# A change to a kernel

A Trainium2 kernel in Tile for eight cores. Each change is traced through the code before it is run; then its result is given, and at the end why.

## The inputs

From the reference program:

~~~python
D_MODEL = 1024
BATCH = 1
SEQ = 2048
DEPTH = 1
GRID_W = 64
CTX_LEN = 256
MLA_HEADS = 8
MLA_NOPE = 64
MLA_ROPE = 32
MLA_V = 64
Q_LORA = 256
KV_LORA = 128
MLA_WIDTH = MLA_HEADS * MLA_V
NA_HEADS = 8
NA_DIM = 64
NA_KR = 8
NA_KC = 16
NA_WIDTH = NA_HEADS * NA_DIM
ROPE_THETA = 10000.0
Q_BLOCK = 128
EPS = 1e-6
KV_SPLITS = (KV_LORA, MLA_ROPE, NA_WIDTH, NA_WIDTH)
Q_SPLITS = (Q_LORA, MLA_WIDTH, NA_WIDTH, NA_WIDTH, D_MODEL, D_MODEL)
KV_COLS = KV_LORA + MLA_ROPE + 2 * NA_WIDTH
IN_WIDTH = KV_COLS + Q_LORA + MLA_WIDTH + 2 * NA_WIDTH + 2 * D_MODEL
kernel_name = "hybrid_mla_natten_gated_dit_layer"
_drawn_inputs = setup_float32
def setup_float32(seed: int = 0) -> dict:
    key = jax.random.key(0)
    ks = jax.random.split(key, 20)
    n = jax.random.normal
    D = D_MODEL
    return {
        "x": n(ks[0], (BATCH, SEQ, D), jnp.float32),
        "c": n(ks[1], (BATCH, D), jnp.float32),
        "ctx": n(ks[2], (BATCH, CTX_LEN, D), jnp.float32),
        "c_ctx": n(ks[3], (D,), jnp.float32),
        "w_mod": n(ks[4], (DEPTH, D, 3 * D), jnp.float32) * (0.5 * D ** -0.5),
        "b_mod": n(ks[5], (DEPTH, 3 * D), jnp.float32) * 0.01,
        "norm_g": 1.0 + 0.05 * n(ks[6], (DEPTH, D), jnp.float32),
        "w_in": n(ks[7], (DEPTH, D, IN_WIDTH), jnp.float32) * D ** -0.5,
        "g_cq": 1.0 + 0.05 * n(ks[8], (DEPTH, Q_LORA), jnp.float32),
        "w_uq": n(ks[9], (DEPTH, Q_LORA, MLA_HEADS * (MLA_NOPE + MLA_ROPE)), jnp.float32) * Q_LORA ** -0.5,
        "g_ckv": 1.0 + 0.05 * n(ks[10], (DEPTH, KV_LORA), jnp.float32),
        "w_ukv": n(ks[11], (DEPTH, KV_LORA, MLA_HEADS * (MLA_NOPE + MLA_V)), jnp.float32) * KV_LORA ** -0.5,
        "rpb": 0.02 * n(ks[12], (DEPTH, NA_HEADS, 2 * NA_KR - 1, 2 * NA_KC - 1), jnp.float32),
        "w_oa": n(ks[13], (DEPTH, MLA_WIDTH, D), jnp.float32) * MLA_WIDTH ** -0.5,
        "w_ob": n(ks[14], (DEPTH, NA_WIDTH, D), jnp.float32) * NA_WIDTH ** -0.5,
        "w_out": n(ks[15], (DEPTH, D, D), jnp.float32) * D ** -0.5,
        "final_g": 1.0 + 0.05 * n(ks[16], (D,), jnp.float32),
    }
def setup_float32(seed=0):
    import zlib
    import numpy as np
    out = dict(_drawn_inputs(seed))
    spreads = {}
    factors = {'ctx': 6.11,
     'c_ctx': 2.781,
     'b_mod': 8.0,
     'norm_g': 8.0,
     'g_cq': 8.0,
     'w_uq': 6.605,
     'g_ckv': 8.0,
     'rpb': 64.0}
    for name, (base, spread) in spreads.items():
        noise = np.random.default_rng([zlib.crc32(name.encode()), seed]).standard_normal(out[name].shape)
        drawn = base * np.exp(spread * noise) if base else spread * noise
        out[name] = __import__('jax').numpy.asarray(drawn.astype(out[name].dtype))
    for name, factor in factors.items():
        out[name] = (out[name] * factor).astype(out[name].dtype)
    return out
def setup_inputs():
    return {k: jnp.asarray(v).astype(jnp.bfloat16) for k, v in setup_float32(0).items()}
~~~

## The kernel

This version passes the check below.

~~~python
import contextlib
import ml_dtypes
import numpy as np
import concourse.bass as bass
import concourse.tile as tile
from concourse import mybir
from concourse.libnrt import PhysicalAddress, get_dma_mask_from_physical, logical_to_physical_core_id
F32, F16, BF = mybir.dt.float32, mybir.dt.float16, mybir.dt.bfloat16
AX = mybir.AxisListType
OP = mybir.AluOpType
AF = mybir.ActivationFunctionType
G8 = [list(range(8))]
ALL = ("core_a", "core_b", "hbm")
NEG = -1.0e30
C_CKV, C_KB, C_VB, C_CQ, C_ZA, C_QB, C_ZB, C_GA, C_GB = 0, 160, 672, 1184, 1440, 1952, 2464, 2976, 4000
def input_shard_spec():
    return {
        "x": (None, ALL, None),
        "ctx": (None, ALL, None),
        "w_mod": (None, None, ALL),
        "b_mod": (None, ALL),
        "rpb": (None, ALL, None, None),
    }
def to_rank0(logical, node):
    src = logical_to_physical_core_id(logical, node, trn_type="TRN2")
    dst = logical_to_physical_core_id(logical - logical % 8, node, trn_type="TRN2")
    return PhysicalAddress.from_phys(dst), get_dma_mask_from_physical(src, dst)
def rope_tables():
    kt = np.zeros((8, 64, 288), np.float32)
    qt = np.zeros((8, 128, 2, 256), np.float32)
    freqs = 10000.0 ** (-np.arange(8, dtype=np.float64) / 8)
    sc = 96.0 ** -0.5
    for r in range(8):
        t = r * 256 + np.arange(256)
        pos = np.stack([t // 64, t % 64])
        for p in range(32):
            h, b, j = p // 16, (p % 16) // 8, p % 8
            ang = (pos[h].astype(np.float32) * np.float32(freqs[j])).astype(np.float64)
            c, s = np.cos(ang), np.sin(ang) * (-1.0 if b == 0 else 1.0)
            kt[r, p, :256], kt[r, 32 + p, :256] = c, s
            kt[r, p, 256:] = 1.0
            for g in range(4):
                qt[r, g * 32 + p, 0], qt[r, g * 32 + p, 1] = c * sc, s * sc
    return kt, qt
def toeplitz_selector():
    e = np.zeros((32, 64, 64), np.float32)
    for kc in range(64):
        for w in range(64):
            o = kc - w + 15
            if 0 <= o < 31:
                e[o, kc, w] = 1.0
    return e
def column_mask():
    w = np.arange(64)
    c0 = np.clip(w - 8, 0, 48)
    kc = np.arange(64)
    ok = (kc[None, :] >= c0[:, None]) & (kc[None, :] < c0[:, None] + 16)
    return np.where(ok, 0.0, NEG).astype(np.float32)
def kernel(tc: tile.TileContext, ins: dict, outs: list) -> None:
    nc = tc.nc
    pid = nc.sync.partition_id()
    rk_np, rq_np = rope_tables()
    ropek_d = nc.inline_tensor(rk_np, name="rope_k")
    ropeq_d = nc.inline_tensor(rq_np, name="rope_q")
    sel_d = nc.inline_tensor(toeplitz_selector().astype(ml_dtypes.bfloat16), name="toep_sel")
    mask_d = nc.inline_tensor(column_mask(), name="col_mask")
    id16_d = nc.inline_tensor(np.eye(128, dtype=np.float16), name="ident16")
    idbf_d = nc.inline_tensor(np.eye(128).astype(ml_dtypes.bfloat16), name="identbf")
    w_in = ins["w_in"][0].rearrange("(k p) c -> p k c", p=128)
    def weave(*streams):
        units = []
        for si, (lst, lo, hi) in enumerate(streams):
            n = len(lst)
            units += [(lo + (hi - lo) * (i + 0.5) / n, si, i, f) for i, f in enumerate(lst)]
        for u in sorted(units, key=lambda u: u[:3]):
            u[3]()
    with contextlib.ExitStack() as es:
        ms = contextlib.ExitStack()
        EN = mybir.EngineType
        ms.enter_context(tc.manual_schedule(engines={EN.PE, EN.Pool, EN.Activation, EN.DVE}))
        cst = es.enter_context(tc.sbuf_pool(name="cst", bufs=1))
        w8 = es.enter_context(tc.sbuf_pool(name="w8", bufs=8))
        act = es.enter_context(tc.sbuf_pool(name="act", bufs=1))
        dr = es.enter_context(tc.tile_pool(name="dr", bufs=1, space=bass.MemoryType.DRAM))
        xtmp = es.enter_context(tc.sbuf_pool(name="xtmp", bufs=1))
        early = contextlib.ExitStack()
        wp = early.enter_context(tc.sbuf_pool(name="wp", bufs=1))
        tmp = wp
        ps_f = es.enter_context(tc.psum_pool(name="ps_f", bufs=5))
        ps_t = es.enter_context(tc.psum_pool(name="ps_t", bufs=2))
        ps_o = es.enter_context(tc.psum_pool(name="ps_o", bufs=1))
        def fill(shape, dt=F32):
            return ps_f.tile(shape, dt, name="f", tag="f")
        def side(shape, dt=F32):
            return ps_t.tile(shape, dt, name="st", tag="t")
        def after(dma, other):
            tc.add_manual_dep(
                dma.ins, other.ins.name,
                mybir.DependencyInfo(mybir.DependencyClass.Sync, mybir.DependencyReason.DATA), reason="DMA turn")
        turn = []
        def queued(d, dep=None):
            if dep is not None:
                after(d, dep)
            if len(turn) >= 3:
                after(d, turn[-3])
            turn.append(d)
        def loadw(name, c0, n, pool=None, dep=None):
            t = wp.tile([128, 8, n], BF, name=name) if pool is None else pool.tile([128, 8, n], BF, name="w8", tag="w8")
            for h in range(0, 8, 4):
                queued(nc.sync.dma_start(out=t[:, h : h + 4, :], in_=w_in[:, h : h + 4, c0 : c0 + n]), dep)
            return t
        sm = cst.tile([16, 128], BF, name="sm")
        sv = cst.tile([11, 128], BF, name="sv")
        sg = cst.tile([3, 128], BF, name="sg")
        idbf = cst.tile([128, 128], BF, name="idbf")
        id16 = cst.tile([128, 128], F16, name="id16")
        xt = act.tile([128, 2, 1024], BF, name="xt")
        ct = wp.tile([32, 1024], BF, name="ct")
        wm = wp.tile([128, 8, 384], BF, name="wm")
        rpbs = cst.tile([15, 31], BF, name="rpbs")
        sel = wp.tile([32, 64, 64], BF, name="sel")
        cmask = cst.tile([64, 64], F32, name="cmask")
        def row(ap):
            return ap.rearrange("(r f) -> r f", f=128)
        wmv = ins["w_mod"][0].rearrange("(k p) c -> p k c", p=128)
        epst = cst.tile([128, 1], F32, name="epst")
        nc.vector.memset(epst[:], 1e-6)
        pre = cst.tile([128, 2], F32, name="pre")
        nc.sync.dma_start(out=xt[:, 0, :], in_=ins["x"][0, 0:128, :])
        nc.scalar.dma_start(out=xt[:, 1, :], in_=ins["x"][0, 128:256, :])
        nc.gpsimd.dma_start(out=sm[0:8, :], in_=row(ins["c"][0]))
        nc.sync.dma_start(out=idbf[:], in_=idbf_d[:, :])
        nc.gpsimd.dma_start(out=sm[8:16, :], in_=row(ins["c_ctx"][:]))
        nc.scalar.dma_start(out=id16[:], in_=id16_d[:, :])
        nc.scalar.activation(pre[:, 1:2], epst[:], AF.Tanh)
        nc.sync.dma_start(out=wm[:, 0:4, :], in_=wmv[:, 0:4, :])
        nc.sync.dma_start(out=ct[:], in_=ins["ctx"][0])
        nc.sync.dma_start(out=wm[:, 4:8, :], in_=wmv[:, 4:8, :])
        nc.gpsimd.dma_start(out=sv[0:8, :], in_=row(ins["norm_g"][0]))
        nc.gpsimd.dma_start(out=sv[8:11, :], in_=row(ins["b_mod"][0]))
        nc.gpsimd.dma_start(out=sg[0:2, :], in_=row(ins["g_cq"][0]))
        nc.gpsimd.dma_start(out=sg[2:3, :], in_=row(ins["g_ckv"][0]))
        Wckv = loadw("Wckv", C_CKV, 160)
        ones_bf = cst.tile([128, 512], BF, name="ones_bf")
        nc.vector.memset(ones_bf[:], 1.0)
        ones16 = cst.tile([128, 128], F16, name="ones16")
        nc.vector.memset(ones16[:], 1.0)
        mhalf = cst.tile([128, 3], F32, name="mhalf")
        nc.vector.memset(mhalf[:], -0.5)
        ssq = cst.tile([128, 3], F32, name="ssq")
        nc.vector.memset(ssq[:], 1.0)
        qT = act.tile([128, 2048], F16, name="qT")
        kT = act.tile([128, 2048], F16, name="kT")
        kTc = act.tile([128, 256], F16, name="kTc")
        V = act.tile([128, 18, 65], BF, name="V")
        nc.vector.memset(V[:, :, 64:65], 2.0)
        rpbT = cst.tile([32, 15], BF, name="rpbT")
        nc.vector.memset(rpbT[:], 0.0)
        for t in (kTc, kT, qT):
            nc.vector.memset(t[96:128, :], 0.0)
        for t in (kTc, kT):
            nc.gpsimd.memset(t[96:97, :], 256.0)
        def warm(n):
            p = fill([128, 512])
            for i in range(n):
                nc.tensor.matmul(p[:], ones_bf[:, 0:128], ones_bf[:], start=True, stop=True)
        warm(7)
        smp = side([128, 16], BF)
        nc.tensor.transpose(smp[:], sm[:], idbf[0:16, 0:16])
        warm(4)
        junk = wp.tile([128, 1024], BF, name="junk")
        junk2 = wp.tile([128, 1024], BF, name="junk2")
        th = cst.tile([128, 16], F32, name="th")
        sil = cst.tile([128, 16], F32, name="sil")
        sch = cst.tile([128, 2, 16], F16, name="sch")
        nc.scalar.activation(junk[:], xt[:, 0, :], AF.Square, accum_out=ssq[:, 0:1])
        nc.scalar.activation(th[:], smp[:], AF.Tanh, scale=0.5)
        nc.vector.tensor_tensor_reduce(
            junk2[:], xt[:, 1, :], xt[:, 1, :], 1.0, 0.0, OP.mult, OP.add, ssq[:, 1:2])
        rstd = cst.tile([128, 3], F32, name="rstd")
        nc.vector.tensor_scalar(rstd[:, 0:2], ssq[:, 0:2], 1.0 / 1024, 1e-6, OP.mult, OP.add)
        nc.gpsimd.tensor_tensor(rstd[:, 0:2], rstd[:, 0:2], mhalf[:, 0:2], op=OP.pow)
        nc.vector.scalar_tensor_tensor(sil[:], th[:], 1.0, smp[:], OP.add, OP.mult)
        nc.vector.tensor_scalar(sch[:, 0, :], sil[:], 0.5, None, op0=OP.mult)
        nc.vector.scalar_tensor_tensor(sch[:, 1, :], sil[:], 0.5, sch[:, 0, :], OP.mult, OP.subtract)
        scv = sch[:].rearrange("p l (s k) -> p l s k", s=2)
        nc.scalar.activation(junk[0:32, :], ct[:], AF.Square, accum_out=ssq[0:32, 2:3])
        smt = cst.tile([128, 14], F32, name="smt")
        dg = cst.tile([128, 3, 128], F16, name="dg")
        mps = side([128, 3, 2, 2])
        for k in range(8):
            for j in range(3):
                nc.tensor.matmul(
                    mps[:, j, :, :], wm[:, k, j * 128 : (j + 1) * 128], scv[:, :, :, k], start=(k == 0 and j == 0),
                    stop=(k == 7), skip_group_check=True)
        svp = fill([128, 11], BF)
        nc.tensor.transpose(svp[:], sv[:], idbf[0:11, 0:11])
        rstc = cst.tile([128, 1], F32, name="rstc")
        nc.vector.tensor_scalar(rstc[:], ssq[:, 2:3], 1.0 / 1024, 1e-6, OP.mult, OP.add)
        for t in range(2):
            nc.vector.tensor_scalar(dg[:, t, :], id16[:], rstd[:, t : t + 1], None, op0=OP.mult)
        nc.vector.tensor_copy(smt[:, 0:11], svp[:])
        modl = cst.tile([128, 3, 2], F32, name="modl")
        nc.vector.tensor_reduce(modl[:], mps[:].rearrange("p j l s -> p j s l"), axis=AX.X, op=OP.add)
        nc.vector.tensor_tensor(
            modl[:], modl[:], smt[:, 8:11].unsqueeze(2).to_broadcast([128, 3, 2]), op=OP.add
        )
        ma = cst.tile([128, 8, 6], F32, name="ma")
        with tc.collective(replica_groups=G8, shared_outs=[ma[:]], sems=1) as cc:
            inc = cc.remote_dma_broadcast_einops(
                ma[:], modl[:].rearrange("p j s -> p (j s)"), remote_sem=cc.sems[0], repeat="R p c -> S p R c"
            )
            mod_sent = cc.last_trigger
            cc.wait_inc(cc.sems[0], inc, acquire=[ma[:]])
        nc.gpsimd.tensor_tensor(rstc[:], rstc[:], mhalf[:, 2:3], op=OP.pow)
        nc.vector.tensor_scalar(dg[:, 2, :], id16[:], rstc[:], None, op0=OP.mult)
        cxp = side([128, 8, 32])
        xps = []
        for k in range(0, 8, 2):
            p = fill([128, 2, 256])
            for j in range(2):
                kc = slice((k + j) * 128, (k + j + 1) * 128)
                for t in range(2):
                    nc.tensor.matmul(
                        p[:, j, t * 128 : (t + 1) * 128], xt[:, t, kc], dg[:, t, :], start=True, stop=True
                    )
                xps.append(p[:, j, :])
        for k in range(8):
            nc.tensor.matmul(cxp[:, k, :], ct[:, k * 128 : (k + 1) * 128], dg[0:32, 2, 0:32], start=True, stop=True)
        sgp = side([128, 3], BF)
        nc.tensor.transpose(sgp[:], sg[:], idbf[0:3, 0:3])
        nc.vector.tensor_copy(smt[:, 11:14], sgp[:])
        warm(4)
        mav = ma[:].rearrange("p r (j s) -> p (r j) s", s=2)
        sa = cst.tile([128, 2, 8], F32, name="sa")
        ss_ = cst.tile([128, 2, 8], F32, name="ss_")
        nc.vector.scalar_tensor_tensor(
            sa[:],
            mav[:, 8:16, :].rearrange("p k s -> p s k"),
            1.0,
            smt[:, 0:8].unsqueeze(1).to_broadcast([128, 2, 8]),
            OP.add,
            OP.mult,
        )
        nc.vector.tensor_copy(ss_[:], mav[:, 0:8, :].rearrange("p k s -> p s k"))
        hT = act.tile([128, 8, 288], F16, name="hT")
        cxs = wp.tile([128, 8, 32], F32, name="cxs")
        def evac(kk, on_dve):
            if on_dve:
                nc.vector.tensor_scalar(
                    hT[:, kk, 0:256], xps[kk], sa[:, 0, kk : kk + 1], ss_[:, 0, kk : kk + 1], OP.mult, OP.add)
            else:
                nc.scalar.activation(
                    hT[:, kk, 0:256], xps[kk], AF.Identity, scale=sa[:, 0, kk : kk + 1], bias=ss_[:, 0, kk : kk + 1])
        nc.vector.tensor_tensor(cxs[:], cxp[:], sa[:, 1, :].unsqueeze(2).to_broadcast([128, 8, 32]), op=OP.mult)
        nc.gpsimd.tensor_tensor(
            hT[:, :, 256:288], cxs[:], ss_[:, 1, :].unsqueeze(2).to_broadcast([128, 8, 32]), op=OP.add)
        for kk in range(8):
            evac(kk, kk % 2 == 1)
        nc.scalar.activation(pre[:, 0:1], epst[:], AF.Ln)
        Wcq = loadw("Wcq", C_CQ, 256, dep=mod_sent)
        rpk = wp.tile([64, 288], F32, name="rpk")
        queued(nc.sync.dma_start(
            out=rpk[:], in_=ropek_d[bass.ds(pid, 1), :, :].rearrange("o p t -> (o p) t")), mod_sent)
        Wkb = loadw("Wkb", C_KB, 512, w8, mod_sent)
        wuqs = wp.tile([128, 2, 8, 96], BF, name="wuqs")
        queued(nc.sync.dma_start(
            out=wuqs[:], in_=ins["w_uq"][0].rearrange("(k p) (h c) -> p k h c", p=128, h=8)), mod_sent)
        wukv = wp.tile([128, 8, 128], BF, name="wukv")
        queued(nc.sync.dma_start(out=wukv[:], in_=ins["w_ukv"][0].rearrange("p (h c) -> p h c", h=8)), mod_sent)
        rpq = wp.tile([128, 2, 256], F32, name="rpq")
        queued(nc.sync.dma_start(
            out=rpq[:], in_=ropeq_d[bass.ds(pid, 1), :, :, :].rearrange("o p a t -> (o p) a t")), mod_sent)
        for t, d in ((rpbs, ins["rpb"][0, 0]), (sel, sel_d[:, :, :]), (cmask, mask_d[:, :])):
            queued(nc.sync.dma_start(out=t[:], in_=d), mod_sent)
        Wqb = loadw("Wqb", C_QB, 512, w8, mod_sent)
        Wvb = loadw("Wvb", C_VB, 512, w8, mod_sent)
        wkr = wp.tile([128, 8, 64], BF, name="wkr")
        nc.gpsimd.tensor_copy(wkr[:, :, 0:32], Wckv[:, :, 128:160])
        for hh in range(2):
            for b in range(2):
                o = hh * 16 + b * 8
                i = hh * 16 + (1 - b) * 8
                nc.gpsimd.tensor_copy(wkr[:, :, 32 + o : 40 + o], Wckv[:, :, 128 + i : 136 + i])
        wuq = wp.tile([128, 2, 1024], BF, name="wuq")
        for k in range(2):
            rv_ = wuq[:, k, 512:768].rearrange("p (h c) -> p h c", h=8)
            nc.gpsimd.tensor_copy(rv_, wuqs[:, k, :, 64:96])
            pv_ = wuq[:, k, 768:1024].rearrange("p (h c) -> p h c", h=8)
            for hh in range(2):
                for b in range(2):
                    o = hh * 16 + b * 8
                    i = hh * 16 + (1 - b) * 8
                    nc.gpsimd.tensor_copy(pv_[:, :, o : o + 8], wuqs[:, k, :, 64 + i : 72 + i])
        for k in range(2):
            nc.gpsimd.tensor_copy(
                wuq[:, k, 0:512].rearrange("p (h c) -> p h c", h=8), wuqs[:, k, :, 0:64])
        def proj(out_ap, W, c0, n, ntok):
            for k in range(8):
                nc.tensor.matmul(out_ap, W[:, k, c0 : c0 + n], hT[:, k, 0:ntok], start=(k == 0), stop=(k == 7))
        kbs = wp.tile([64, 8, 288], F16, name="kbs")
        qbs = wp.tile([64, 8, 256], F16, name="qbs")
        def na_proj(W, dst, n, c):
            p = fill([128, 512])
            proj(p[:, 0:n], W, c * 128, 128, n)
            scl = 0.125 if n == 256 else 1.0
            return lambda: (
                nc.scalar.activation(dst[:, 2 * c, :], p[0:64, 0:n], AF.Copy, scale=scl),
                nc.vector.tensor_scalar(dst[:, 2 * c + 1, :], p[64:128, 0:n], scl, None, op0=OP.mult),
            )
        sq = wp.tile([128, 3, 288], BF, name="sq")
        rk = wp.tile([128, 288], F32, name="rk")
        rq = wp.tile([128, 256], F32, name="rq")
        ckn = wp.tile([128, 288], F16, name="ckn")
        cqn = wp.tile([128, 2, 256], F16, name="cqn")
        ksend = wp.tile([96, 8, 288], F16, name="ksend")
        qsend = wp.tile([96, 8, 256], F16, name="qsend")
        kr1 = wp.tile([32, 288], F32, name="kr1")
        kr2 = wp.tile([32, 288], F32, name="kr2")
        ckp, krp, cqv = fill([128, 512]), fill([128, 512]), fill([128, 2, 256])
        proj(ckp[:, 0:288], Wckv, 0, 128, 288)
        nc.scalar.activation(sq[:, 0, :], ckp[:, 0:288], AF.Square)
        for j in range(2):
            proj(cqv[:, j, :], Wcq, j * 128, 128, 256)
        nc.scalar.activation(sq[:, 1:3, 0:256], cqv[:], AF.Square)
        nrm, nrq = side([128, 512]), side([128, 512])
        nc.tensor.matmul(nrm[:, 0:288], ones_bf[:, 0:128], sq[:, 0, :], start=True, stop=True)
        nc.scalar.activation(rk[:], nrm[:, 0:288], AF.Ln, scale=1.0 / 128, bias=epst[:])
        proj(krp[0:64, 0:288], wkr, 0, 64, 288)
        for j in range(2):
            nc.tensor.matmul(nrq[:, 0:256], ones_bf[:, 0:128], sq[:, 1 + j, 0:256], start=(j == 0), stop=(j == 1))
        nc.scalar.activation(rq[:], nrq[:, 0:256], AF.Ln, scale=1.0 / 256, bias=epst[:])
        nc.scalar.activation(rk[:], rk[:], AF.Exp, scale=-0.5)
        nc.scalar.activation(rq[:], rq[:], AF.Exp, scale=-0.5)
        nc.vector.tensor_tensor(kr1[:], krp[0:32, 0:288], rpk[0:32, :], op=OP.mult)
        nc.vector.tensor_tensor(kr2[:], krp[32:64, 0:288], rpk[32:64, :], op=OP.mult)
        nc.vector.tensor_tensor(kr1[:], kr1[:], kr2[:], op=OP.add)
        nc.vector.tensor_copy(ksend[64:96, :, :], kr1[:].unsqueeze(1).to_broadcast([32, 8, 288]))
        na_proj(Wkb, kbs, 288, 0)()
        e1 = na_proj(Wkb, kbs, 288, 1)
        nc.vector.scalar_tensor_tensor(ckn[:], ckp[:, 0:288], smt[:, 13:14], rk[:], OP.mult, OP.mult)
        for j in range(2):
            nc.vector.scalar_tensor_tensor(
                cqn[:, j, :], cqv[:, j, :], smt[:, 11 + j : 12 + j], rq[:], OP.mult, OP.mult)
        e1()
        e2 = na_proj(Wkb, kbs, 288, 2)
        e2()
        na_proj(Wkb, kbs, 288, 3)()
        rpbT_p = side([31, 15], BF)
        nc.tensor.transpose(rpbT_p[:], rpbs[:], idbf[0:15, 0:15])
        nc.vector.tensor_copy(rpbT[0:31, :], rpbT_p[:])
        SCL = float(96.0 ** -0.5)
        def upq(c0):
            p = fill([128, 2, 256])
            for j in range(2):
                for k in range(2):
                    nc.tensor.matmul(
                        p[:, j, :], wuq[:, k, c0 + j * 128 : c0 + j * 128 + 128], cqn[:, k, :], start=(k == 0), stop=(k == 1))
            return p
        def upk(h):
            p = fill([128, 512])
            for e in range(2):
                nc.tensor.matmul(
                    p[e * 64 : e * 64 + 64, 0:288], wukv[:, h + e, 0:64], ckn[:], start=True, stop=True)
            nc.scalar.copy(ksend[0:64, h, :], p[0:64, 0:288])
            nc.vector.tensor_copy(ksend[0:64, h + 1, :], p[64:128, 0:288])
        q1 = wp.tile([128, 2, 256], F32, name="q1")
        q2 = wp.tile([128, 2, 256], F32, name="q2")
        for h in range(0, 4, 2):
            upk(h)
        for i, (c0, qq) in enumerate(((512, q1), (768, q2))):
            nc.vector.tensor_tensor(
                qq[:], upq(c0)[:], rpq[:, i, :].unsqueeze(1).to_broadcast([128, 2, 256]), op=OP.mult)
        qe = qsend[:].rearrange("p (c e) t -> p c e t", e=2)
        q4 = qsend[:].rearrange("p (c e) t -> p c e t", e=4)
        for c in range(2):
            pn = upq(c * 256)
            for e in range(2):
                nc.scalar.activation(
                    qe[0:64, 2 * c : 2 * c + 2, e, :], pn[e * 64 : e * 64 + 64, :, :], AF.Copy, scale=SCL)
        for e in range(4):
            es_ = slice(e * 32, e * 32 + 32)
            (nc.gpsimd if e == 0 else nc.vector).tensor_tensor(q4[64:96, :, e, :], q1[es_, :, :], q2[es_, :, :], op=OP.add)
        for h in range(4, 8, 2):
            upk(h)
        tb2 = wp.tile([128, 14, 64], BF, name="tb2")
        def toep(hf):
            bp = fill([64, 32, 16])
            for kc in range(32):
                nc.tensor.matmul(bp[:, kc, 0:15], sel[:, hf * 32 + kc, :], rpbT[:], start=True, stop=True)
            cs = slice(hf * 32, hf * 32 + 32)
            def evac_():
                for par in range(2):
                    d0 = 1 - par
                    nc.vector.tensor_tensor(
                        tb2[par * 64 : par * 64 + 64, :, cs], bp[:, :, d0 : d0 + 14].rearrange("p c d -> p d c"),
                        cmask[:, cs].unsqueeze(1).to_broadcast([64, 14, 32]), op=OP.add)
            return evac_
        bt0 = toep(0)
        with tc.collective(replica_groups=G8, shared_outs=[qT[:], kT[:], kTc[:]], sems=1) as cc:
            s = cc.sems[0]
            n = cc.remote_dma_broadcast_einops(
                kT[0:96, :].rearrange("p (r t) -> p r t", r=8), ksend[:, :, 0:256], remote_sem=s,
                rearrange="R p S t -> S p R t")
            n += cc.remote_dma_broadcast_einops(
                kTc[0:96, :].rearrange("p (r t) -> p r t", r=8), ksend[:, :, 256:288], remote_sem=s,
                rearrange="R p S t -> S p R t")
            for qd in range(4):
                n += cc.remote_dma_broadcast_einops(
                    qT[0:96, qd * 512 : (qd + 1) * 512].rearrange("p (r t) -> p r t", r=8),
                    qsend[:, :, qd * 64 : (qd + 1) * 64], remote_sem=s,
                    rearrange="R p S t -> S p R t")
            x1_sent = cc.last_trigger
            cc.wait_inc(s, n, acquire=[qT[:], kT[:], kTc[:]])
        Wza = loadw("Wza", C_ZA, 512, w8, x1_sent)
        Wzb = loadw("Wzb", C_ZB, 512, w8, x1_sent)
        Wgb = [loadw("Wgb", C_GB + j * 512, 512, w8, x1_sent) for j in range(2)]
        Wga = [loadw("Wga", C_GA, 512, w8, x1_sent)]
        vsend = wp.tile([128, 3, 8, 64], BF, name="vsend")
        vbs = wp.tile([128, 3, 8, 64], BF, name="vbs")
        def v_lat(t):
            n = 128 if t < 2 else 32
            vp = fill([128, 512])
            nc.tensor.matmul(vp[0:n, :], ckn[:, t * 128 : t * 128 + n], wukv[:, :, 64:128], start=True, stop=True)
            nc.scalar.copy(vsend[0:n, t, :, :], vp[0:n, :].rearrange("p (h f) -> p h f", h=8))
        def v_nb(t):
            vp = fill([128, 512])
            if t == 2:
                for k in range(8):
                    for j in range(4):
                        nc.tensor.matmul(
                            vp[j * 32 : j * 32 + 32, 0:128], hT[:, k, 256:288], Wvb[:, k, j * 128 : j * 128 + 128],
                            start=(k == 0), stop=(k == 7), tile_position=(0, j * 32))
                for j in range(4):
                    nc.scalar.copy(
                        vbs[0:32, 2, 2 * j : 2 * j + 2, :],
                        vp[j * 32 : j * 32 + 32, 0:128].rearrange("p (h f) -> p h f", h=2))
                return
            for k in range(8):
                nc.tensor.matmul(
                    vp[:], hT[:, k, t * 128 : t * 128 + 128], Wvb[:, k, :], start=(k == 0), stop=(k == 7))
            nc.scalar.copy(vbs[:, t, :, :], vp[:].rearrange("p (h f) -> p h f", h=8))
        for t in range(3):
            v_lat(t)
        na_proj(Wqb, qbs, 256, 0)()
        bt0()
        for c in range(1, 4):
            na_proj(Wqb, qbs, 256, c)()
        toep(1)()
        NV = [640, 512, 512, 512, 512]
        J0 = [2, 6, 4, 2, 0]
        btab = []
        def build_tables():
            for v in range(5):
                nr = NV[v] // 64
                t = cst.tile([128, NV[v] + 256], BF, name=f"btab{v}")
                nc.gpsimd.memset(t[:, NV[v] :], 0.0)
                tv = t[:, 0 : NV[v]].rearrange("p (r c) -> p r c", c=64)
                if v == 0:
                    nc.gpsimd.memset(tv[:, 8:10, :], NEG)
                    nc.gpsimd.tensor_copy(tv[:, 1:8, :], tb2[:, 3:10, :])
                    nc.gpsimd.memset(tv[64:128, 0, :], NEG)
                    nc.gpsimd.tensor_copy(tv[0:64, 0, :], tb2[0:64, 2, :])
                    nc.gpsimd.tensor_copy(tv[64:128, 8, :], tb2[64:128, 10, :])
                else:
                    nc.gpsimd.tensor_copy(tv[:, :, :], tb2[:, J0[v] : J0[v] + nr, :])
                btab.append(t)
        kbT2 = act.tile([128, 2048], F16, name="kbT")
        qbT2 = act.tile([128, 2048], F16, name="qbT")
        kbTc2 = act.tile([128, 256], F16, name="kbTc")
        kbT, qbT, kbTc = kbT2[0:64, :], qbT2[0:64, :], kbTc2[0:64, :]
        Vn = act.tile([128, 18, 64], BF, name="Vn")
        vcd = dr.tile([8, 32, 64], BF, name="vcd")
        vnd = dr.tile([8, 32, 64], BF, name="vnd")
        vv = V[:, 0:16, 0:64].rearrange("p (r a) f -> p r a f", a=2)
        vnv = Vn[:, 0:16, :].rearrange("p (r a) f -> p r a f", a=2)
        mla = {}
        mark = {}
        def s_stream(qd):
            cols = qT[:, qd * 512 : (qd + 1) * 512]
            mx = xtmp.tile([128, 4, 5], F32, name="mxa", bufs=2)
            mla[qd] = [mx, None, None]
            def main(i, o):
                s = fill([128, 512])
                nc.tensor.matmul(
                    s[:], cols[:, i * 128 : (i + 1) * 128], kT[:, o * 512 : o * 512 + 512], start=True, stop=True)
                nc.vector.tensor_reduce(mx[:, i, o : o + 1], s[:], axis=AX.X, op=OP.max)
            def ctxp(i2):
                s = fill([128, 512])
                for j in range(2):
                    i = i2 * 2 + j
                    nc.tensor.matmul(
                        s[:, j * 256 : j * 256 + 256], cols[:, i * 128 : (i + 1) * 128], kTc[:, :], start=True, stop=True)
                nc.vector.tensor_reduce(
                    mx[:, i2 * 2 : i2 * 2 + 2, 4], s[:].rearrange("p (i k) -> p i k", i=2), axis=AX.X, op=OP.max)
            us = [lambda i=i, o=o: main(i, o) for i in range(4) for o in range(4)]
            us += [lambda i2=i2: ctxp(i2) for i2 in range(2)]
            return us
        s0 = s_stream(0)
        weave((s0[:9], 0.0, 1.0), ([lambda t=t: v_nb(t) for t in range(3)], 0.0, 1.0))
        outs2 = [V[:], vcd[:], qbT, kbT, kbTc, Vn[:], vnd[:]]
        with tc.collective(replica_groups=G8, shared_outs=outs2, sems=1) as cc:
            s = cc.sems[0]
            n = cc.remote_dma_broadcast_einops(
                kbT.rearrange("p (r t) -> p r t", r=8), kbs[:, :, 0:256], remote_sem=s,
                rearrange="R p S t -> S p R t")
            n += cc.remote_dma_broadcast_einops(
                kbTc.rearrange("p (r t) -> p r t", r=8), kbs[:, :, 256:288], remote_sem=s,
                rearrange="R p S t -> S p R t")
            n += cc.remote_dma_broadcast_einops(
                qbT.rearrange("p (r t) -> p r t", r=8), qbs[:], remote_sem=s,
                rearrange="R p S t -> S p R t")
            n += cc.remote_dma_broadcast_einops(
                vv, vsend[:, 0:2, :, :], remote_sem=s, rearrange="R p a S f -> S p R a f")
            n += cc.remote_dma_broadcast_einops(
                vcd[:], vsend[0:32, 2, :, :], remote_sem=s, rearrange="R t S f -> S R t f")
            n += cc.remote_dma_broadcast_einops(
                vnv, vbs[:, 0:2, :, :], remote_sem=s, rearrange="R p a S f -> S p R a f")
            n += cc.remote_dma_broadcast_einops(
                vnd[:], vbs[0:32, 2, :, :], remote_sem=s, rearrange="R t S f -> S R t f")
            x2_sent = cc.last_trigger
            build_tables()
            cc.wait_inc(s, n, acquire=outs2)
        nc.gpsimd.dma_start(
            out=V[:, 16:18, 0:64], in_=vcd[:].rearrange("r t f -> (r t) f").rearrange("(a p) f -> p a f", p=128))
        nc.gpsimd.dma_start(
            out=Vn[:, 16:18, :], in_=vnd[:].rearrange("r t f -> (r t) f").rearrange("(a p) f -> p a f", p=128))
        for t in (qbT2, kbT2, kbTc2):
            queued(nc.sync.dma_start(out=t[64:128, :], in_=t[0:64, :]))
        early.close()
        late = es.enter_context(tc.sbuf_pool(name="late", bufs=1, reuse_waits="tile"))
        tmp = es.enter_context(tc.sbuf_pool(name="tmp", bufs=2, reuse_waits="tile"))
        Wga.append(loadw("Wga", C_GA + 512, 512, w8))
        def loadrows(ap):
            t = w8.tile([128, 4, 1024], BF, name="w8", tag="w8")
            for h in range(2):
                queued(nc.sync.dma_start(
                    out=t[:, 2 * h : 2 * h + 2, :], in_=ap[h * 256 : h * 256 + 256, :].rearrange("(k p) c -> p k c", p=128)))
            return t
        wout = [loadrows(ins["w_out"][0, j * 512 : (j + 1) * 512, :]) for j in range(2)]
        wob = loadrows(ins["w_ob"][0])
        woa = loadrows(ins["w_oa"][0])
        fg = cst.tile([128, 512], BF, name="fg")
        for h in range(2):
            queued(nc.sync.dma_start(
                out=fg[h * 64 : h * 64 + 64, :],
                in_=ins["final_g"][h * 512 : h * 512 + 512].unsqueeze(0).to_broadcast([64, 512])))
        half = cst.tile([128, 128], F32, name="half")
        for a in range(2):
            for b in range(2):
                nc.gpsimd.tensor_copy(
                    half[a * 64 : a * 64 + 64, b * 64 : b * 64 + 64], id16[a * 64 : a * 64 + 64, a * 64 : a * 64 + 64])
        szT = late.tile([128, 2, 4, 256], BF, name="szT")
        tg = late.tile([128, 2, 8, 256], F16, name="tg")
        zlate = []
        def gate_z(br, W, c):
            p = fill([128, 2, 256])
            for j in range(2):
                proj(p[:, j, :], W, (c * 2 + j) * 128, 128, 256)
            tz = tmp.tile([128, 512], F32, name="tz", bufs=1)
            pf = p[:].rearrange("p a f -> p (a f)")
            nc.scalar.activation(tz[:], pf, AF.Tanh, scale=0.5)
            zlate.append(lambda: nc.vector.scalar_tensor_tensor(
                szT[:, br, c * 2 : c * 2 + 2, :].rearrange("p a f -> p (a f)"), tz[:], 1.0, pf, OP.add, OP.mult))
        def gate_g(br, W, c):
            p = fill([128, 2, 256])
            for j in range(2):
                proj(p[:, j, :], W[c // 2], ((c % 2) * 2 + j) * 128, 128, 256)
            nc.scalar.activation(
                tg[:, br, c * 2 : c * 2 + 2, :].rearrange("p a f -> p (a f)"),
                p[:].rearrange("p a f -> p (a f)"), AF.Tanh, scale=0.5)
        gbc = cst.tile([128, 1024], F32, name="gbc")
        gd = tmp.tile([128, 8, 128], F16, name="gd", bufs=1)
        gh = cst.tile([128, 8], F32, name="gh")
        nc.gpsimd.tensor_scalar(gh[:], mav[:, 16:24, 0], 0.5, None, op0=OP.mult)
        nc.gpsimd.tensor_tensor(
            gd[:], id16[:].unsqueeze(1).to_broadcast([128, 8, 128]),
            gh[:].unsqueeze(2).to_broadcast([128, 8, 128]), op=OP.mult)
        def gate_bc(hf):
            gp = fill([128, 512])
            for j in range(4):
                nc.tensor.matmul(gp[:, j * 128 : (j + 1) * 128], ones16[:], gd[:, hf * 4 + j, :], start=True, stop=True)
            nc.scalar.copy(gbc[:, hf * 512 : hf * 512 + 512], gp[:])
        def gate_fold(i):
            hs = slice((i % 2) * 512, (i % 2) * 512 + 512)
            w = wout[i // 8][:, (i // 2) % 4, hs]
            nc.gpsimd.tensor_tensor(w, w, gbc[:, hs], op=OP.mult)
        osA = act.tile([64, 4, 8, 64], BF, name="osA")
        orA = act.tile([64, 4, 8, 64], BF, name="orA")
        osB = act.tile([128, 2, 8, 64], BF, name="osB")
        orB = act.tile([128, 2, 8, 64], BF, name="orB")
        yB = late.tile([128, 8, 256], BF, name="yB")
        na = {}
        def na_geom(i):
            R, c = i % 8, i // 8
            p_ = 2 * R + c
            var = {0: 1, 1: 2, 14: 3, 15: 4}.get(p_, 0)
            t0 = {0: 0, 1: 0, 14: 12, 15: 12}.get(p_, p_ - 2)
            return R, c, p_, var, t0, NV[var]
        def na_s(i, part):
            if part == 0:
                for e in range(2):
                    na[i + e] = [fill([128, 512]), None]
            else:
                for e in range(2):
                    na[i + e][1] = fill([128, 512])
            for e in range(2):
                R, c, p_, var, t0, nw = na_geom(i + e)
                hp = slice(e * 64, e * 64 + 64)
                q, k, kc = qbT2[hp, p_ * 128 : (p_ + 1) * 128], kbT2[hp, :], kbTc2[hp, :]
                sA, sB = na[i + e][:2]
                if part == 0:
                    nc.tensor.matmul(sA[:], q, k[:, t0 * 128 : t0 * 128 + 512], start=True, stop=True)
                    continue
                if nw > 512:
                    nc.tensor.matmul(sB[:, 0:128], q, k[:, t0 * 128 + 512 : t0 * 128 + 640], start=True, stop=True)
                nc.tensor.matmul(sB[:, nw - 512 : nw - 256], q, kc, start=True, stop=True)
            for e in range(2):
                R, c, p_, var, t0, nw = na_geom(i + e)
                n = nw + 256
                if part == 0:
                    lg = tmp.tile([128, 896], F32, name="lg", bufs=3)
                    mx = tmp.tile([128, 2], F32, name="mx", bufs=3)
                    nc.vector.tensor_tensor_reduce(
                        lg[:, 0:512], na[i + e][0][:], btab[var][:, 0:512], 1.0, -3.0e38, OP.add, OP.max, mx[:, 0:1])
                    na[i + e] += [lg, mx]
                    continue
                sA, sB, lg, mx = na[i + e]
                nc.vector.tensor_tensor_reduce(
                    lg[:, 512:n], sB[:, 0 : n - 512], btab[var][:, 512:n], 1.0, mx[:, 0:1], OP.add, OP.max, mx[:, 1:2])
                nm = tmp.tile([128, 1], F32, name="nm", bufs=3)
                nc.vector.tensor_scalar(nm[:], mx[:, 1:2], -1.0, None, op0=OP.mult)
                na[i + e] = [lg, nm]
        def na_e(i):
            n = na_geom(i)[5] + 256
            lg, nm = na[i]
            pr = tmp.tile([128, 896], BF, name="pr", bufs=3)
            rs = tmp.tile([128, 1], F32, name="rs", bufs=5)
            nc.scalar.activation(pr[:, 0:n], lg[:, 0:n], AF.Exp, bias=nm[:], accum_out=rs[:])
            na[i] = [pr, rs]
        def na_t(i):
            R, c, p_, var, t0, nw = na_geom(i)
            pr, rs = na[i]
            nt = nw // 128
            tp = fill([128, 7, 128], BF)
            for j in range(nt + 2):
                nc.tensor.transpose(tp[:, j, :], pr[:, j * 128 : (j + 1) * 128], idbf[:])
            pt = tmp.tile([128, 7, 128], BF, name="pt")
            nc.scalar.copy(pt[:, 0 : nt + 2, :], tp[:, 0 : nt + 2, :])
            na[i] = [pt, rs]
        def na_v(i):
            R, c, p_, var, t0, nw = na_geom(i)
            pt, rs = na.pop(i)
            nt = nw // 128
            on = fill([128, 64])
            for j in range(nt + 2):
                vt = t0 + j if j < nt else 16 + j - nt
                nc.tensor.matmul(on[:], pt[:, j, :], Vn[:, vt, :], start=(j == 0), stop=(j == nt + 1))
            ri = tmp.tile([128, 1], F32, name="ri")
            nc.vector.reciprocal(ri[:], rs[:])
            nc.vector.tensor_scalar(osB[:, c, R, :], on[:], ri[:], 0.5, OP.mult, OP.mult)
        def na_stream(lo, hi):
            us = []
            def unit(f, i):
                if lo <= i < hi:
                    us.append(lambda: f(i))
            for i in range(lo, hi + 4, 2):
                unit(lambda i: na_s(i, 0), i)
                unit(na_v, i - 4)
                unit(na_t, i - 2)
                unit(lambda i: na_s(i, 1), i)
                unit(na_v, i - 3)
                unit(na_t, i - 1)
                unit(na_e, i)
                unit(na_e, i + 1)
            return us
        def fin(qd):
            mx = mla[qd][0]
            m1 = tmp.tile([128, 4], F32, name="m1")
            nc.vector.tensor_reduce(m1[:], mx[:], axis=AX.X, op=OP.max)
            m16 = tmp.tile([128, 4], F16, name="m16")
            nc.vector.tensor_scalar(m16[:], m1[:], -1.0 / 256, None, op0=OP.mult)
            mt = fill([128, 512])
            for i in range(4):
                nc.tensor.matmul(
                    mt[:, i * 128 : (i + 1) * 128], m16[:, i : i + 1].to_broadcast([128, 128]), id16[:],
                    start=True, stop=True)
            nc.vector.tensor_copy(qT[96:97, qd * 512 : (qd + 1) * 512], mt[96:97, :])
        def t_stream(qd):
            cols = qT[:, qd * 512 : (qd + 1) * 512]
            st_ = {}
            def score(kt):
                st = side([128, 512])
                lk = kT[:, kt * 128 : (kt + 1) * 128] if kt < 16 else kTc[:, (kt - 16) * 128 : (kt - 15) * 128]
                nc.tensor.matmul(st[:], lk, cols, start=True, stop=True)
                pt = tmp.tile([128, 512], BF, name="pta", bufs=4)
                nc.scalar.activation(pt[:], st[:], AF.Exp)
                st_[kt] = pt
            def value(kt):
                if kt == 0:
                    mla[qd][1] = ps_o.tile([128, 4, 65], F32, name="oacc", tag="o")
                o_ = mla[qd][1]
                pt = st_.pop(kt)
                for i in range(4):
                    nc.tensor.matmul(
                        o_[:, i, :], pt[:, i * 128 : (i + 1) * 128], V[:, kt, :],
                        start=(kt == 0 and i == 0), stop=(kt == 17), skip_group_check=True)
                if kt == 17:
                    ri = tmp.tile([128, 4], F32, name="ria")
                    nc.vector.reciprocal(ri[:], o_[:, :, 64])
                    ov = osA[:, qd, :, :].rearrange("t (i e) f -> t i e f", e=2)
                    for e in range(2):
                        mark["os"] = nc.vector.tensor_tensor(
                            ov[:, :, e, :], o_[e * 64 : e * 64 + 64, :, 0:64],
                            ri[e * 64 : e * 64 + 64, :].unsqueeze(2).to_broadcast([64, 4, 64]), op=OP.mult)
            def step(k):
                if k < 18:
                    score(k)
                if k >= 2:
                    value(k - 2)
            return [lambda k=k: step(k) for k in range(20)]
        def send_back(src, dst, c, i):
            n = tail.remote_dma_broadcast_einops(
                dst[:, c, :, :], src[:, c, :, :], remote_sem=tail.sems[i], rearrange="R p S f -> S p R f")
            tail.wait_inc(tail.sems[i], n, acquire=[dst[:, c, :, :]])
        def exchange_back(src, dst, c):
            with tc.collective(replica_groups=G8, shared_outs=[dst[:, c, :, :]], sems=1) as cc:
                n = cc.remote_dma_broadcast_einops(
                    dst[:, c, :, :], src[:, c, :, :], remote_sem=cc.sems[0], rearrange="R p S f -> S p R f")
                cc.wait_inc(cc.sems[0], n, acquire=[dst[:, c, :, :]])
        def b_stream(c):
            oz = tmp.tile([128, 4, 128], BF, name="ozb", bufs=2)
            cs = slice(c * 128, (c + 1) * 128)
            def tr():
                tp = fill([128, 4, 128], BF)
                sv = orB[:, c, :, :].rearrange("p h f -> p (h f)")
                for j in range(4):
                    nc.tensor.transpose(tp[:, j, :], sv[:, j * 128 : (j + 1) * 128], idbf[:])
                nc.vector.tensor_tensor(oz[:], tp[:], szT[:, 1, :, cs], op=OP.mult)
            def mm(j4):
                p = fill([128, 4, 128])
                for j in range(4):
                    jj = j4 * 4 + j
                    for k in range(4):
                        nc.tensor.matmul(
                            p[:, j, :], wob[:, k, jj * 128 : (jj + 1) * 128], oz[:, k, :], start=(k == 0), stop=(k == 3))
                nc.vector.scalar_tensor_tensor(
                    yB[:, j4 * 4 : j4 * 4 + 4, cs], tg[:, 1, j4 * 4 : j4 * 4 + 4, cs], 1.0, p[:], OP.add, OP.mult)
            return [tr] + [lambda j=j: mm(j) for j in range(2)]
        def o_stream(qd):
            ts = slice(qd * 64, qd * 64 + 64)
            d = {}
            def u0():
                tp = fill([128, 4, 64], BF)
                sv = orA[:, qd, :, :].rearrange("p h f -> p (h f)")
                for j in range(4):
                    nc.tensor.transpose(tp[:, j, :], sv[:, j * 128 : (j + 1) * 128], idbf[0:64, 0:64])
                d["oz"] = tmp.tile([128, 4, 64], BF, name="oz")
                nc.vector.tensor_tensor(d["oz"][:], tp[:], szT[:, 0, :, ts], op=OP.mult)
                d["yT"] = tmp.tile([128, 8, 64], BF, name="yT")
            def u1(hf):
                oz, yT = d["oz"], d["yT"]
                p = fill([128, 4, 64])
                for j in range(4):
                    for k in range(4):
                        nc.tensor.matmul(
                            p[:, j, :], woa[:, k, (hf * 4 + j) * 128 : (hf * 4 + j + 1) * 128], oz[:, k, :],
                            start=(k == 0), stop=(k == 3))
                t = tmp.tile([128, 4, 64], F32, name="yt")
                nc.vector.scalar_tensor_tensor(
                    t[:], tg[:, 0, hf * 4 : hf * 4 + 4, ts], 1.0, p[:], OP.add, OP.mult)
                nc.vector.tensor_tensor(yT[:, hf * 4 : hf * 4 + 4, :], t[:], yB[:, hf * 4 : hf * 4 + 4, ts], op=OP.add)
            def u2(part):
                yT = d["yT"]
                if part == 0:
                    d["p"] = fill([128, 512])
                p = d["p"]
                b = (qd % 2) * 64
                for k in range(5) if part == 0 else range(5, 9):
                    for hf in range(2):
                        if k == 0:
                            w, v = idbf[:, b : b + 64], xt[:, qd // 2, hf * 512 : hf * 512 + 512]
                        else:
                            w, v = yT[:, k - 1, :], wout[(k - 1) // 4][:, (k - 1) % 4, hf * 512 : hf * 512 + 512]
                        nc.tensor.matmul(p[hf * 64 : hf * 64 + 64, :], w, v, start=(k == 0), stop=(k == 8))
                if part == 1:
                    jk = tmp.tile([128, 512], BF, name="jk", bufs=1)
                    d["so"] = tmp.tile([128, 1], F32, name="so")
                    nc.scalar.activation(jk[:], p[:], AF.Square, accum_out=d["so"][:])
            def u3():
                sp = fill([128, 1])
                nc.tensor.matmul(sp[:], half[:], d["so"][:], start=True, stop=True)
                rv = tmp.tile([128, 1], F32, name="rv")
                nc.vector.tensor_scalar(rv[:], sp[:], 1.0 / 1024, 1e-6, OP.mult, OP.add)
                d["rr"] = tmp.tile([128, 1], F32, name="rr")
                nc.gpsimd.tensor_tensor(d["rr"][:], rv[:], mhalf[:, 0:1], op=OP.pow)
                d["pf"] = tmp.tile([128, 512], F32, name="pf", bufs=1)
                nc.vector.tensor_tensor(d["pf"][:], d["p"][:], fg[:], op=OP.mult)
            def u4():
                res = tmp.tile([128, 512], BF, name="res")
                mark["res"] = nc.vector.tensor_scalar(res[:], d["pf"][:], d["rr"][:], None, op0=OP.mult)
                for arm in tc.SwitchCoreId([EN.Pool], n=256):
                    pa, mask = to_rank0(arm.logical, arm.node_id_4)
                    rank = arm.logical % 8
                    tail.remote_dma(
                        gs[qd][:, rank, :], res[:], remote_sem=tail.sems[2 + qd], pid=pa.pnc, routing_id=pa.rid,
                        dma_engine_mask=mask)
                    if rank == 0:
                        n = sum(bin(to_rank0(arm.logical + k, arm.node_id_4)[1]).count("1") for k in range(8))
                        tail.wait_inc(tail.sems[2 + qd], n, acquire=[gs[qd][:]])
            def u5(late=None):
                g = gs[qd]
                ov = outs[0][0].rearrange("(r q t) d -> t q r d", q=4, t=64)
                for hf in range(2):
                    d_ = nc.sync.dma_start(
                        out=ov[:, qd, :, hf * 512 : hf * 512 + 512], in_=g[hf * 64 : hf * 64 + 64, :, :])
                    if late is not None:
                        after(d_, mark[late])
            return [u0, lambda: u1(0), lambda: u1(1), lambda: u2(0), lambda: u2(1), u3, u4, u5]
        gz = [lambda b=b, W=W, c=c: gate_z(b, W, c) for b, W in ((0, Wza), (1, Wzb)) for c in range(2)]
        gb = [lambda hf=hf: gate_bc(hf) for hf in range(2)]
        gg = [lambda b=b, W=W, c=c: gate_g(b, W, c) for b, W in ((1, Wgb), (0, Wga)) for c in range(4)]
        gf = [lambda k=k: gate_fold(k) for k in range(16)]
        def zpop():
            while zlate:
                zlate.pop(0)()
        weave((s0[9:], 0.0, 0.65), (gz[:3], 0.0, 1.0), ([zpop] * 2, 0.3, 0.95))
        fin(0)
        zpop()
        gz[3]()
        zpop()
        ms.close()
        ms.enter_context(tc.manual_schedule(engines={EN.PE, EN.Pool}))
        weave(
            (t_stream(0), 0.0, 1.0), (s_stream(1), 0.0, 0.8), (na_stream(0, 6), 0.0, 1.0), (gg[:2] + gb, 0.1, 0.8),
            ([lambda: fin(1)], 0.9, 0.92))
        exchange_back(osA, orA, 0)
        weave(
            (t_stream(1), 0.0, 1.0), (s_stream(2), 0.0, 0.8), (na_stream(6, 12), 0.0, 0.95), (gg[2:4], 0.1, 1.0),
            (gf, 0.0, 1.0), ([lambda: fin(2)], 0.9, 0.92))
        exchange_back(osB, orB, 0)
        exchange_back(osA, orA, 1)
        gs = [w8.tile([128, 8, 512], BF, name="w8", tag="w8") for _ in range(4)]
        for g in gs:
            nc.gpsimd.memset(g[:], 0.0)
        weave(
            (t_stream(2), 0.0, 1.0), (s_stream(3), 0.0, 0.8), (na_stream(12, 16), 0.0, 0.7),
            (gg[4:] + b_stream(0), 0.0, 1.0), ([lambda: exchange_back(osB, orB, 1)], 0.8, 0.9), ([lambda: fin(3)], 0.9, 0.92))
        ms.close()
        es.enter_context(tc.manual_schedule(engines={EN.PE, EN.Pool, EN.Activation, EN.DVE}))
        o0, o1, o2, o3 = (o_stream(i) for i in range(4))
        tail = es.enter_context(tc.collective(
            replica_groups=G8, shared_outs=[orA[:, 2, :, :], orA[:, 3, :, :]] + [g[:] for g in gs], sems=6))
        send_back(osA, orA, 2, 0)
        bs = b_stream(1)
        o0[0]()
        bs[0]()
        o0[1]()
        mid = o0[2:5] + bs[1:2] + o0[5:7] + bs[2:] + o1[:1] + [o0[7]] + o1[1:5] + o2[:1] + o1[5:7] + o2[1:3]
        weave((t_stream(3), 0.0, 1.0), (mid, 0.0, 0.85))
        send_back(osA, orA, 3, 1)
        for u in o2[3:5] + [lambda: o1[7]("os")] + o3[:1] + o2[5:6] + o3[1:2] + o2[6:7] + o3[2:7]:
            u()
        o2[7]("res")
        o3[7]()
~~~

## The check

Each version is built for the chip and then run in the instruction-level simulator with its race detector on. The run must end, and the outputs must be finite and agree with the reference within bounds. A version can fail by a data race, a semaphore race, a deadlock, NaN or inf, wrong values, a read of memory that it has not written, or a refusal by the build. The simulator fills memory that was never written with NaN and refuses most reads of bytes that still belong to an earlier tile. Tile gives a tile its slot at its first write; tiles of one tag take their slots in the order in which the code first writes them, while other ready work may be reordered; a deadlock over slots is found when the kernel is built. The race detector takes semaphore waits and drains, with what follows from them, as order. Queue order serves between TensorE's matmuls and transposes, except in the row-tile case below; on another engine it does not order a compute instruction's write after an earlier compute instruction's read, whatever the distance. It also counts as data races, when nothing orders them, two engines on one PSUM bank and 32-partition quadrant, reads included; two matmuls from different row tiles of one tiling mode into one bank and quadrant; and two Pool instructions in which different Q7 cores both read or both write the same 16 partitions, the cores being counted from each operand's start partition. A wait on an engine's compute instruction covers its earlier compute instructions. Most reads of SBUF or PSUM bytes last written under another tensor's name are refused, padding included.

## Change 1, to the kernel above

~~~diff
--- before.py
+++ after.py
@@ -827,25 +827,25 @@
         weave((s0[9:], 0.0, 0.65), (gz[:3], 0.0, 1.0), ([zpop] * 2, 0.3, 0.95))
         fin(0)
         zpop()
-        gz[3]()
-        zpop()
         ms.close()
         ms.enter_context(tc.manual_schedule(engines={EN.PE, EN.Pool}))
+        gs = []
+        def make_gs():
+            for _ in range(4):
+                gs.append(w8.tile([128, 8, 512], BF, name="w8", tag="w8"))
+                nc.gpsimd.memset(gs[-1][:], 0.0)
+        def at(t, f):
+            return ([f], t, t)
+        nas = na_stream(0, 16)
         weave(
-            (t_stream(0), 0.0, 1.0), (s_stream(1), 0.0, 0.8), (na_stream(0, 6), 0.0, 1.0), (gg[:2] + gb, 0.1, 0.8),
-            ([lambda: fin(1)], 0.9, 0.92))
-        exchange_back(osA, orA, 0)
-        weave(
-            (t_stream(1), 0.0, 1.0), (s_stream(2), 0.0, 0.8), (na_stream(6, 12), 0.0, 0.95), (gg[2:4], 0.1, 1.0),
-            (gf, 0.0, 1.0), ([lambda: fin(2)], 0.9, 0.92))
-        exchange_back(osB, orB, 0)
-        exchange_back(osA, orA, 1)
-        gs = [w8.tile([128, 8, 512], BF, name="w8", tag="w8") for _ in range(4)]
-        for g in gs:
-            nc.gpsimd.memset(g[:], 0.0)
-        weave(
-            (t_stream(2), 0.0, 1.0), (s_stream(3), 0.0, 0.8), (na_stream(12, 16), 0.0, 0.7),
-            (gg[4:] + b_stream(0), 0.0, 1.0), ([lambda: exchange_back(osB, orB, 1)], 0.8, 0.9), ([lambda: fin(3)], 0.9, 0.92))
+            at(-0.02, gz[3]), at(-0.01, zpop),
+            (t_stream(0), 0.0, 1.06), (t_stream(1), 1.0, 2.06), (t_stream(2), 2.0, 3.0),
+            (s_stream(1), -0.06, 0.84), (s_stream(2), 0.94, 1.84), (s_stream(3), 1.9, 2.78),
+            at(0.92, lambda: fin(1)), at(1.92, lambda: fin(2)), at(2.88, lambda: fin(3)),
+            (nas, -0.03, 2.55), (gb, 0.2, 0.4), (gg, 0.15, 2.6), (gf, 0.9, 1.9),
+            at(1.09, lambda: exchange_back(osA, orA, 0)), at(1.5, lambda: exchange_back(osB, orB, 0)),
+            at(2.09, lambda: exchange_back(osA, orA, 1)), at(2.58, lambda: exchange_back(osB, orB, 1)),
+            at(2.65, make_gs), (b_stream(0), 2.75, 3.0))
         ms.close()
         es.enter_context(tc.manual_schedule(engines={EN.PE, EN.Pool, EN.Activation, EN.DVE}))
         o0, o1, o2, o3 = (o_stream(i) for i in range(4))
~~~

### Trace

1. The diff, hunk by hunk.
- `gz[3]()` and `zpop()` move from before `ms.close()` into the weave at -0.02 and -0.01. They touch PSUM tag `f`, `tz` (bufs=1), `szT` and the `Wzb` slot of tag `w8`.
- `gs` becomes an empty list that `make_gs` fills at 2.65 with four `w8` tiles and Pool memsets.
- `at(t, f)` makes a one-unit stream at a fixed position.
- Three `na_stream` calls become `na_stream(0, 16)` over (-0.03, 2.55). This touches `na`, `lg`, `pr`, `rs`, `pt` and `osB`.
- The three weaves become one. It affects the `t_stream`, `s_stream` and `fin` placements, `ps_o`, `mxa`, `pta`, `gg`, `gb` and `gf`.
- The four `exchange_back` calls move to fixed positions 1.09, 1.5, 2.09 and 2.58. They touch `osA`, `osB`, `orA`, `orB` and one semaphore each.
- `b_stream(0)` moves to (2.75, 3.0).

2. How positions sort. `weave` places unit i of n at `lo + (hi - lo) * (i + 0.5) / n`. With lo = hi = t, the unit sits exactly at t. Code is traced in the sorted order, so Tile sees reads and writes in that order. A read traced before the write of its bytes depends on no later write.

3. The moved gate. The first `s_stream(1)` unit is at -0.06 + 0.9·0.5/18 = -0.035, then `gz[3]` at -0.02 and `zpop` at -0.01. The first NA unit is at -0.03 + 0.0202 = -0.0098, just after. Does a held `f` slot block PE? `gate_z` holds one of 5 slots until the multiply in `zpop`, which is the next unit. The earlier `zpop` emptied `zlate`, so the single `tz` buffer already has its reader traced. This closes.

4. `mxa` has bufs=2. All three `s_stream(1..3)` calls run while the arguments are formed, but slots are taken at first write. `mx` for 2 is first written at about 0.965 and needs the slot of 0, whose last reader was `fin(0)`, before the weave. `mx` for 3 is first written at about 1.924 and needs the slot of 1, read by `fin(1)` at 0.92. This closes.

5. Row 96 of `qT`. `fin(1)` at 0.92 follows the end of `s_stream(1)` (last unit 0.815) and precedes `t_stream(1)` step 0 at 1.0265. `fin(2)` at 1.92 follows 1.815 and precedes 2.025. `fin(3)` at 2.88 follows 2.756 and precedes the tail. This closes on the arithmetic.

6. Overlapping `t_stream`s and the single `ps_o` slot. `t_stream(0)` step 19 is at 1.06·19.5/20 = 1.0335 and holds `value(17)` and the `osA` writes. `t_stream(1)` first writes its `oacc` in step 2, at 1 + 1.06·2.5/20 = 1.1325. The next pair is 2.0335 against 2.125. So the old accumulator's last reader is always traced before the new first write. `pta` holds only kt = 17 of the old stream plus the new kt = 0 at that point, under 4. No cycle.

7. `exchange_back(osA, orA, 0)` at 1.09 comes after 1.0335, and the second `osA` exchange at 2.09 comes after 2.0335. Each source slice is complete. This closes.

8. `exchange_back(osB, orB, 0)` at 1.5 reads all of `src[:, c, :, :]` with c = 0. The bytes are written only by `nc.vector.tensor_scalar(osB[:, c, R, :], ...)` in `na_v(i)`, with `R, c = i % 8, i // 8`. Are `na_v(0)` to `na_v(7)` all traced before 1.5?
Count the units of `na_stream(0, 16)`:
- i=0 gives s0, s1, e, e: 4 units, indices 0 to 3.
- i=2 adds t(0) and t(1): 6 units, indices 4 to 9.
- i=4 has 8 units, indices 10 to 17, with v0 at 11 and v1 at 14.
- i=6 takes 18 to 25 (v2, v3), and i=8 takes 26 to 33 (v4, v5).
- i=10 takes 34 to 41: s0(10) 34, v6 35, t8 36, s1(10) 37, v7 38.
- i=12 ends at 49, i=14 at 57, i=16 (v12, t14, v13, t15) at 61, i=18 (v14, v15) at 63. The total is 64.

The spacing is 2.58/64 = 0.0403125. `na_v(6)` is at -0.03 + 35.5·0.0403125 = 1.401. `na_v(7)` is at -0.03 + 38.5·0.0403125 = 1.522, which is after 1.5.

9. What the exchange then reads. Slice `osB[:, 0, 7, :]` has no writer before the send. `osB` is a bufs=1 tile of `act`; nothing memsets it, and `na_v(7)` is its only writer for c = 0, R = 7. Could an earlier round have filled it? No: `osB` is written once per position and the kernel has no loop. Could Tile move `na_v(7)` in front, since DVE is outside the manual schedule? The send is traced first, so the only tracked relation is that the later write must wait for the read. The remote DMA therefore reads 64 columns of unwritten bytes on all 128 partitions, on every core.

10. The consequence. The rearrange `R p S f -> S p R f` gives the S = 7 slab to rank 7, whose `orB[:, 0]` is filled from unwritten bytes of every sender. `b_stream(0)` transposes `orB[:, 0]` and puts it through `wob` into `yB`. The simulator's fill would appear there as NaN if the read itself were let through. The read is the earlier event.

11. The second `osB` exchange is at 2.58. `na_v(15)` is index 63, at -0.03 + 63.5·0.0403125 = 2.5298, before it. This one is complete, so the slip is confined to c = 0.

12. `make_gs` at 2.65. Tag `w8` is used in the order Wkb, Wqb, Wvb, Wza, Wzb, Wgb0, Wgb1, Wga0, Wga1, wout0, wout1, wob, woa, then four `gs`. The `gs` tiles need slots whose readers are the `gate_g` matmuls. The last `gg` unit is at 0.15 + 2.45·7.5/8 = 2.447. Pool waits only on work traced earlier, so there is no cycle.

13. The remaining tags. At `e(i+1)` four `rs` are live against bufs=5, and two `pr` against 3. `gb` lies at 0.25 and 0.35, before the first fold at about 0.93. `b_stream(0)` starts at about 2.79, after the `gg` units that write `tg[:, 1]`. All close.

14. Weighing. No build cycle or PSUM conflict was found. One fault is certain on every schedule: the exchange at 1.5 reads `osB[:, 0, 7, :]`, whose writer sits at 1.522. The forecast is a read of never-written memory. The neighbouring possibility is that the same bytes are reported as NaN further on.

Verdict before the run: it reads memory that it has not written, or goes out of bounds (chance of passing: 4 in 100).

### Result

The version read memory that it had not written, or went out of bounds.

~~~text
concourse.bass_interp.WorkerFailure: Worker process crashed during simulation: 1 (exit code 1), 2 (exit code 1), 5 (exit code 1), 6 (exit code 1), 7 (exit code 1), 8 (exit code 1)
Worker 1 raised RuntimeError: Attempt to read data for sbuf tensor osB_823 (id: 99) accessed memory that's uninitialized
(The other workers' errors are in this exception's `raised`, and on stderr.)
~~~

## Trying a fix

Steps 8 and 9 found this fault. The message's `osB_823` is the bufs=1 tile `osB`; "uninitialized" is its slice `osB[:, 0, 7, :]`, read by `exchange_back(osB, orB, 0)` at 1.5 while `na_v(7)` stands at 1.522. The exchange has to be traced after that unit; the other three already follow their writers.

~~~diff
--- before.py
+++ after.py
@@ -844,5 +844,5 @@
             at(0.92, lambda: fin(1)), at(1.92, lambda: fin(2)), at(2.88, lambda: fin(3)),
             (nas, -0.03, 2.55), (gb, 0.2, 0.4), (gg, 0.15, 2.6), (gf, 0.9, 1.9),
-            at(1.09, lambda: exchange_back(osA, orA, 0)), at(1.5, lambda: exchange_back(osB, orB, 0)),
+            at(1.09, lambda: exchange_back(osA, orA, 0)), at(1.55, lambda: exchange_back(osB, orB, 0)),
             at(2.09, lambda: exchange_back(osA, orA, 1)), at(2.58, lambda: exchange_back(osB, orB, 1)),
             at(2.65, make_gs), (b_stream(0), 2.75, 3.0))
~~~

At 1.55 the exchange follows `na_v(7)` at 1.522 and precedes the next NA unit at 1.562, so all eight slabs of c = 0 are written. Its reader `b_stream(0)` starts near 2.79, and no tile or byte is added. Pool's later folds depend on nothing that needs the exchange to wait. The remaining risk is a race across the merged weave that the crash hid; slot counts for `w8`, `mxa`, `pta`, `rs` and `ps_o` close. Chance of passing: 88 in 100.

The patched version passed the check.

The run confirms that the exchange at 1.55 reads a fully written slice and that the merged weave holds no further fault the check can see; it was not run on a chip. The patch cures the fault: the write of R = 7 becomes a tracked dependency of the send. It keeps the single weave and gives up only the slightly earlier position of one exchange, 1.5. No other printed place needs mending.

## Why change 1 failed

The rule that decides the case is that a tracked dependency follows the order in which code is traced: `weave` fixes that order by position, and Tile can only make a write traced after a read wait for that read. Before the change, `na_stream(6, 12)` was traced to its end before `exchange_back(osB, orB, 0)`, so no position had to be computed. On a chip the fault would do harm: `S p R f` pushes the S = 7 slab to rank 7, whose `b_stream(0)` would use stale SBUF bytes.

The trace in hindsight. The forecast was right. Step 8 decided it: index 38 of 64 gives 1.522 against 1.5, and the recount agrees. The result settles step 10's doubt whether the read is refused or the bytes travel on as NaN: the read is refused first. The patched version moves only this one exchange, so step 11's finding on the c = 1 exchange stands, and the pass bears out the placements closed in steps 3 to 7, 12 and 13. The trace named no second fault, and the run of the patched version showed none.

To carry over. When separate weaves are merged and a whole-slice send gets a fixed position, compute the position of the last unit that writes that slice and check that it sorts before the send; Tile cannot order a read after a write that is traced later.
